# A change to a kernel

A Trainium2 kernel in raw Bass. Each change is traced through the code before it is run; then its result is given, and at the end why.

## The inputs

From the reference program:

~~~python
D_MODEL = 1024
BATCH = 1
SEQ = 128
DEPTH = 1
DEC_BATCH = 1
DEC_SEQ = 512
PAST_LEN = 256
GRID_W = 64
D_MIX = D_MODEL
D_RWKV = D_MIX // 2
D_CONV = D_MIX - D_RWKV
HEAD_DIM = 64
N_RWKV_HEADS = D_RWKV // HEAD_DIM
CONV_WIDTH = 31
LORA_W = 64
LORA_A = 64
LORA_G = 128
N_GROUPS = 4
N_EXP_PER_GROUP = 8
N_EXPERTS = N_GROUPS * N_EXP_PER_GROUP
TOP_K = 2
D_EXPERT = 256
N_MOD = 6
RMS_EPS = 1e-6
LN_EPS = 1e-5
GN_EPS = 64e-5
SHIFT_COLS = 3 * D_RWKV + LORA_W + LORA_A
IN_COLS = SHIFT_COLS + LORA_G + 2 * D_CONV
kernel_name = 'hymba_rwkv7_conformer_hmoe_diffusion_step'
~~~

The reference program's inputs, by name, type and shape:

~~~text
x_prompt: float32 [1, 128, 1024]
x_sample: float32 [1, 512, 1024]
state_rwkv: float32 [1, 1, 2, 8, 64, 64]
c: float32 [1, 1024]
c_ctx: float32 [1024]
ada_w: float32 [1, 1024, 6144]
ada_b: float32 [1, 6144]
norm1_g: float32 [1, 1024]
w_in: float32 [1, 1024, 2816]
tshift_mu: float32 [1, 2, 1664]
decay_w0: float32 [1, 2, 512]
decay_lora_b: float32 [1, 2, 64, 512]
iclr_a0: float32 [1, 2, 512]
iclr_lora_b: float32 [1, 2, 64, 512]
key_k: float32 [1, 2, 512]
key_a: float32 [1, 2, 512]
bonus_r_k: float32 [1, 2, 8, 64]
gate_lora_b: float32 [1, 128, 512]
gn_g: float32 [1, 512]
gn_b: float32 [1, 512]
conv_dw_w: float32 [1, 31, 512]
conv_dw_b: float32 [1, 512]
conv_ln_g: float32 [1, 512]
conv_ln_b: float32 [1, 512]
w_out: float32 [1, 1024, 1024]
norm2_g: float32 [1, 1024]
router_group_w: float32 [1, 1024, 4]
router_group_b: float32 [1, 4]
router_expert_w: float32 [1, 1024, 32]
router_expert_b: float32 [1, 32]
expert_w_gate: float32 [1, 32, 1024, 256]
expert_w_up: float32 [1, 32, 1024, 256]
expert_w_down: float32 [1, 32, 256, 1024]
final_norm_g: float32 [1024]
~~~

## The kernel

This version passes the check below. Parts that the changes do not touch are left out, as marked.

~~~python
from contextlib import ExitStack
import concourse.bass as bass
from concourse import mybir
F32 = mybir.dt.float32
I32 = mybir.dt.int32
U32 = mybir.dt.uint32
ALU = mybir.AluOpType
ACT = mybir.ActivationFunctionType
AX_X = mybir.AxisListType.X
P = 128
D = 1024
KD = D // P
TP, TS = 128, 512
T = TP + TS
TILES = T // P
# ... lines 16 to 68 left out
        self.eng, self.sem, self.n = eng, sem, 0
# ... lines 70 to 73 left out
    def announce(self, ins, sem, n):
        ins.then_inc(sem, 1)
        self.eng.wait_ge(sem, n)
def build(nc, ins, consts, pos, outs):
    ctx = ExitStack()
    with ctx:
        def sem(name):
            return ctx.enter_context(nc.semaphore(name))
# ... lines 82 to 84 left out
        arena = ctx.enter_context(nc.sbuf_tensor("arena", [P, ARENA], F32))
        psum = [ctx.enter_context(nc.psum_tensor(f"bank{i}", [P, 512], F32)) for i in range(8)]
# ... lines 87 to 99 left out
            def take(self, *shape):
                n = 1
                for s in shape:
                    n *= s
                off = self.at
                self.at += n
                assert self.at <= self.end, (self.at, self.end)
                return view(off, *shape)
# ... lines 108 to 113 left out
        small = keep.take(32)
        rms_eps = small[:, 31:32]
        lorab = keep.take(2, DR)
        def const(name):
            at, n = COFF[name], dict(CONSTS)[name]
            return cst[:, at:at + n] if at < NKEEP else late[:, at - NKEEP:at - NKEEP + n]
        ident, headones, ones = const("ident"), const("headones"), const("ones")
# ... lines 121 to 180 left out
        modrows = dram("modrows", [2, 6 * D])
# ... lines 182 to 207 left out
        def tok_src(i):
            return ins["x_prompt"][0] if i == 0 else ins["x_sample"][0, (i - 1) * P:i * P, :]
# ... lines 210 to 221 left out
        def ada_load(m):
# ... lines 223 to 227 left out
            if m >= 4:
# ... lines 229 to 232 left out
                sp.dma_start(adab[0:2, m % 2],
                             ins["ada_b"][0:1, m * 512:(m + 1) * 512].broadcast_to([2, 512])).then_inc(s_adab[m % 2], 16)
# ... lines 235 to 237 left out
        def sp_front():
# ... lines 239 to 242 left out
            for i in range(TILES):
                sp.dma_start(xt[:, i], tok_src(i)).then_inc(s_xt[i], 16)
# ... lines 245 to 265 left out
        def z_taken_by_scalar(chain, n):
# ... lines 267 to 290 left out
            nc.scalar.activation(dst[:, ZS:ZS + HALF - TP], lo[:, TP:HALF], ACT.Copy).then_inc(s_zeva, 1)
        def act_front():
# ... lines 293 to 317 left out
            def deviation(i):
                chain(nc.scalar.activation(small[:, 8 + i:9 + i], small[:, i:i + 1], ACT.Ln, bias=rms_eps))
                nc.scalar.activation(small[:, 16 + i:17 + i], small[:, 8 + i:9 + i], ACT.Exp, scale=-0.5).then_inc(s_std, 1)
# ... lines 321 to 336 left out
            for part in range(2):
# ... lines 338 to 340 left out
                for k in (4 * part, 4 * part + 1):
                    for c, cols in enumerate((slice(0, P), slice(P, T))):
                        ins_ = nc.scalar.activation(hT[:, k, cols], hT[:, k, cols], ACT.Identity,
                                                    bias=modcol[:, 0, 2 * k + c:2 * k + c + 1],
                                                    scale=modcol[:, 1, 2 * k + c:2 * k + c + 1])
# ... lines 346 to 498 left out
        def pe_front():
# ... lines 500 to 514 left out
            nc.tensor.transpose(psum[3][:, at:at + 16], crow[0:16, :], ident[0:16, 0:16]).then_inc(s_rowsT, 1)
# ... lines 516 to 527 left out
        placed = dram("tokens_with_positions", [TS, D])
# ... lines 529 to 634 left out
        FILLED, READ = {}, {}
# ... lines 636 to 665 left out
        def sp_mix():
            sp = nc.sync
            for ev, u, i in order("sp") + [("final", NU - 1, 0)]:
# ... lines 669 to 710 left out
                elif ev == "final":
# ... lines 712 to 724 left out
                    sp.dma_start(rb[:, 0:4], ins["router_group_b"].broadcast_to([P, 4])).then_inc(s_rw, 16)
                    sp.dma_start(rb[:, 4:36], ins["router_expert_b"].broadcast_to([P, 32])).then_inc(s_rw, 16)
# ... lines 727 to 736 left out
        def pool_mix():
# ... lines 738 to 740 left out
            for i in range(1, TILES):
                if i > 1:
                    pool.wait_ge(s_placest, 16 * (i - 1))
                pool.dma_start(tok_in, tok_src(i)).then_inc(s_sl, 16)
                pool.dma_start(pos_in, pos[(i - 1) * P:i * P, :]).then_inc(s_sl, 16)
                pool.wait_ge(s_placed, i)
                pool.dma_start(placed[(i - 1) * P:i * P, :], tok_in).then_inc(s_placest, 16)
        def act_mix(chain, events):
            act = nc.scalar
            for ev, u, i in events:
# ... lines 751 to 756 left out
                if ev == "xl":
                    act.wait_ge(s_zeva, ZDONE[12])
                    act.wait_ge(s_zevd, ZDONE[12])
                    for d in range(2):
                        for n, (off, ln, at) in enumerate([(ZP, TP, 0), (ZS, TS, TP)]):
                            seg = (d, 0, off, ln, 0)
                            c = PAR["mu"] + 13 * d + 12
                            chain.announce(nc.scalar.activation(xlora[:, d, at:at + ln], previous(zlora, seg), ACT.Copy,
                                                                scale=par[:, c:c + 1]), s_xlA, 2 * d + n + 1)
# ... lines 766 to 801 left out
                elif ev == "square":
                    act.wait_ge(s_shiftD, 3 * u + 2)
                    for n, s in enumerate(segs):
                        ins_ = nc.scalar.activation(T0[:, s[4]:s[4] + s[3]], XK[:, s[4]:s[4] + s[3]], ACT.Square,
                                                    scale=pcol("kk", s[0], s[1]))
# ... lines 807 to 842 left out
                elif ev[:-1] == "mv":
# ... lines 844 to 846 left out
                    chain.announce(nc.scalar.activation(
                        SAV[b][0:64, g0:g0 + 8, C * h:C * h + C],
                        psum[BANK[f"m{q}"]][0:64, :].rearrange("p (n c) -> p n c", c=C), ACT.Copy),
                        s_read[BANK[f"m{q}"]], read_count(u, f"m{q}"))
                elif ev[:-1] == "merge_y":
                    h = int(ev[-1])
                    wait_filled(act, u, f"y{h}")
                    chain.announce(nc.scalar.activation(
                        Y1[32:64, 16 * h:16 * h + 16, :],
                        psum[BANK[f"y{h}"]][32:64, :].rearrange("p (n t) -> p n t", t=32), ACT.Copy),
                        s_read[BANK[f"y{h}"]], read_count(u, f"y{h}"))
                elif ev[:-1] == "merge_z":
                    h = int(ev[-1])
                    wait_filled(act, u, f"z{h}")
                    chain.announce(nc.scalar.activation(
                        GM[b][0:32, 16 * h:16 * h + 16, 32:64],
                        psum[BANK[f"z{h}"]][0:32, :].rearrange("p (n t) -> p n t", t=32), ACT.Copy),
                        s_read[BANK[f"z{h}"]], read_count(u, f"z{h}"))
                elif ev == "T":
                    g, n = step_at(u, i), len(chunks(u, i))
                    act.wait_ge(s_SA, g + 1)
                    for h in range(2):
                        ins_ = nc.scalar.activation(SAV[b][0:64, i::steps(u), C * h:C * h + C],
                                                    psum[6 + h][0:64, 0:n * C].rearrange("p (n c) -> p n c", c=C),
                                                    ACT.Copy)
# ... lines 872 to 874 left out
                elif ev == "final":
                    act.wait_ge(s_slT, 2)
                    chain(nc.scalar.activation(SL[0:64, 0:4], psum[6][0:64, :].rearrange("p (a b) -> p a b", b=P),
                                               ACT.Copy))
                    chain.announce(nc.scalar.activation(SL[0:64, 4:8], psum[7][0:64, :].rearrange("p (a b) -> p a b", b=P),
                                                      ACT.Copy), s_s0, 2)
# ... lines 881 to 883 left out
        def dve_mix(chain, events):
# ... lines 885 to 887 left out
            for ev, u, i in events:
# ... lines 889 to 914 left out
                if ev == "xl":
                    dve.wait_ge(s_zeva, ZDONE[12])
                    for k, (d, off, ln, at) in enumerate([(d, *x) for d in range(2)
# ... lines 918 to 930 left out
                elif ev in ("shift_r", "shift_k", "shift_v"):
# ... lines 932 to 934 left out
                    for n, s in enumerate(segs):
# ... lines 936 to 942 left out
                elif ev in ("scan0", "scan1"):
                    for h in (int(ev[4]),):
                        wait_read(dve, u, f"lw{h}")
                        ins_ = nc.vector.tensor_tensor_scan(CS[:, 512 * h:512 * h + 512], const("scanmask"),
# ... lines 947 to 995 left out
                elif ev == "rk":
                    for n, s in enumerate(segs):
# ... lines 998 to 1003 left out
                elif ev.startswith("gram"):
                    for q in (2 * int(ev[4:]), 2 * int(ev[4:]) + 1):
                        wait_filled(dve, u, f"g{q}")
                        chain.announce(nc.vector.tensor_tensor(
                            GM[b][:, GC * (q % 2) + 4 * (q // 2):GC * (q % 2) + 4 * (q // 2) + 4, :], psum[BANK[f"g{q}"]][:, :].rearrange("p (n c) -> p n c", c=P),
                            const("gmask").unsqueeze(1).broadcast_to([P, 4, P]), ALU.mult),
                            s_read[BANK[f"g{q}"]], read_count(u, f"g{q}"))
                elif ev in ("bonus0", "bonus1"):
                    for h, part in ((int(ev[5]), halves(u)[int(ev[5])]),):
# ... lines 1013 to 1031 left out
                        for n, (y, t) in enumerate(todo_):
# ... lines 1033 to 1043 left out
                elif ev.startswith("inv") and ev[3:].isdigit():
# ... lines 1045 to 1052 left out
                    for t in range(cuts[part], cuts[part + 1], -1):
                        w = [P, t, 16 - t]
                        tmp = WTMP[:, 0:t, t:16]
                        chain(nc.vector.tensor_tensor(tmp, UL[:, 0:t, t:t + 1].broadcast_to(w),
                                                      WI[:, t:t + 1, t:16].broadcast_to(w), ALU.mult))
# ... lines 1058 to 1082 left out
                elif ev == "S":
# ... lines 1084 to 1087 left out
                    new, pc = ST[:, (i + 1) % 2, 0:n], PC[b][:, i::steps(u)].unsqueeze(2).broadcast_to([P, n, C])
# ... lines 1089 to 1107 left out
        def pe_mix(events):
            pe = nc.tensor
            for ev, u, i in events:
# ... lines 1111 to 1118 left out
                if ev == "init":
                    pe.wait_ge(s_sl, 16 * 8)
                    for a in range(8):
                        mm = nc.tensor.transpose(psum[3][:, a * C:(a + 1) * C], SL[0:64, a], ident[0:64, 0:64])
# ... lines 1123 to 1163 left out
                elif ev[:-1] in ("turn_bk", "turn_v"):
                    name = "t" if ev[:-1] == "turn_bk" else "v"
                    pe.wait_ge(s_bk if name == "t" else s_shiftD, (u + 1) * (1 if name == "t" else 3))
                    for q in (int(ev[-1]),):
                        wait_free(pe, u, f"{name}{q}")
                        for n in range(4):
                            g_ = 4 * q + n
                            src = BK[:, g_, :] if name == "t" else VP[:, g_ * C:g_ * C + P]
                            mm = nc.tensor.transpose(psum[BANK[f"{name}{q}"]][:, n * P:(n + 1) * P], src, ident)
# ... lines 1173 to 1222 left out
                elif ev == "X":
# ... lines 1224 to 1233 left out
                    for k, gc_ in enumerate(chunks(u, i)):
# ... lines 1235 to 1239 left out
                elif ev == "T":
                    g = step_at(u, i)
                    pe.wait_ge(s_XS, g + 1)
                    for k, gc_ in enumerate(chunks(u, i)):
# ... lines 1244 to 1248 left out
                elif ev == "S":
# ... lines 1250 to 1254 left out
                    for k, gc_ in enumerate(chunks(u, i)):
# ... lines 1256 to 1260 left out
                elif ev == "Y":
# ... lines 1262 to 1265 left out
                    for part in range(2):
                        for k, gc_ in enumerate(chunks(u, i)):
# ... lines 1268 to 1278 left out
                elif ev == "final":
                    pe.wait_ge(s_ST, step_at(u, 1) + 2)
                    for a in range(8):
                        mm = nc.tensor.transpose(psum[6 + a // 4][0:64, (a % 4) * P:(a % 4 + 1) * P],
                                                 ST[:, 0, a, :], ident)
# ... lines 1284 to 1288 left out
        regp = Region(wbase, low)
# ... lines 1290 to 1292 left out
        LAST_USE = {k: n for n, (_tile, _ranks) in enumerate(ROWS) for k in _ranks}
        tab = regp.take(NSLOT, 4)
        ovid = regp.take(24)
# ... lines 1296 to 1302 stand in the diff
        sq_p = regs.take(PAIRS, TP)
        regs.take(PAIRS, TP)
        assert regs.at <= unit_at + 2 * GC * C + 2 * COLS
        xtmp, xsq = view(xtmp_at, D), regs.take(D)
# ... lines 1307 to 1309 left out
        g1b, gain2 = regs.take(2, D), regs.take(2, D)
        h2 = regs.take(D)
# ... lines 1312 to 1323 left out
        x2d = dram("residual_rows", [T, D])
        slots = dram("slots", [NSLOT * P, 4], I32)
        yexp = dram("expert_rows", [2 * T, D])
        s_modb, s_conv_in = sem("mod_rows_landed"), sem("conv_landed")
# ... lines 1328 to 1331 left out
        s_cn, s_mixc = sem("conv_normed"), sem("conv_mixed")
        s_x2in = sem("residual_landed")
        s_wo, s_x2, s_h2, s_h2st = (sem(n) for n in (
            "w_out_summed", "residual_half_ready", "expert_input_ready", "expert_input_stored"))
        s_xt2, s_xTa, s_xTd, s_lg = (sem(n) for n in (
# ... lines 1337 to 1345 left out
        def sp_out():
            sp = nc.sync
            sp.wait_ge(s_placest, 16 * (TILES - 1))
            sp.wait_ge(s_Y, step_at(NU - 2, steps(NU - 2) - 1) + 1)
            for n in range(len(FIXED_EXPERTS) - 1):
# ... lines 1351 to 1358 stand in the diff
            sp.wait_ge(s_cn, 4)
# ... lines 1360 to 1366 stand in the diff
                sp.dma_start(sh2b[:, c], modrows[c:c + 1, 3 * D:4 * D].broadcast_to([P, D])).then_inc(s_modb, 16)
            sp.dma_start(late, consts[:, NKEEP:NCONST]).then_inc(s_modb, 16)
            sp.wait_ge(s_s0, 2)
            for a in range(8):
# ... lines 1371 to 1376 stand in the diff
            sp = nc.sync
            n = turn_of(i)
# ... lines 1379 to 1383 left out
            for m, name in enumerate(("expert_w_gate", "expert_w_up", "expert_w_down")):
# ... lines 1385 to 1393 left out
        def pe_out():
# ... lines 1395 to 1415 left out
            def router_rows(step):
                if step == 0:
                    pe.wait_ge(s_s0, 2)
                    pe.wait_ge(s_rw, 16 * 7)
                    nc.tensor.transpose(psum[6][:, MCOL:MCOL + 40], mrow[0:40, :], ident[0:40, 0:40]).then_inc(s_rwsum, 1)
# ... lines 1421 to 1439 left out
            for h, (lo, hi) in enumerate(HC):
# ... lines 1441 to 1445 left out
            for h, (lo, hi) in enumerate(HC):
# ... lines 1447 to 1472 left out
            def turn(q):
                i = WTILES[q]
                for h, taken in ((0, s_xTa), (1, s_xTd)):
                    pe.wait_ge(s_x2, 2 * q + h + 1)
                    if q:
                        pe.wait_ge(taken, q)
                    else:
# ... lines 1480 to 1486 stand in the diff
                if q == 0:
                    pe.wait_ge(s_rwtaken, 3)
# ... lines 1489 to 1496 left out
                mm.then_inc(s_lg, 1)
            for q, i in enumerate(WTILES):
                if i == 0:
                    pe.wait_ge(s_mixa, 5)
                for n in range(2):
                    if q >= 2:
                        pe.wait_ge(s_x2, 2 * (q - 2) + n + 1)
# ... lines 1504 to 1513 left out
                    mm.then_inc(s_wo, 1)
# ... lines 1515 to 1528 left out
        def dve_out(chain):
# ... lines 1530 to 1543 left out
            for j in range(4):
                for h, (lo, hi) in enumerate(HC):
# ... lines 1546 to 1552 left out
            for h, (lo, hi) in enumerate(HC):
# ... lines 1554 to 1585 left out
            chain.announce(nc.vector.scalar_tensor_tensor(
                gcol, mcol[:, 0:32].rearrange("p (c m k) -> p c m k", m=2, k=KD)[:, :, 1], 1.0,
                mcol[:, 32:40].unsqueeze(1).broadcast_to([P, 2, KD]), ALU.add, ALU.mult), s_rwtaken, 1)
# ... lines 1589 to 1610 left out
            dve.wait_ge(s_x2in, 16 * (TILES + 1))
            def taken(q):
                dve.wait_ge(s_xt2, 2 * q + 2)
                if q:
                    dve.wait_ge(s_lg, q)
                chain.announce(nc.vector.tensor_copy(xT[:, 4:8], psum[5][:, :].rearrange("p (k t) -> p k t", t=P)),
                             s_xTd, q + 1)
            def residual(q, n):
                i = WTILES[q]
                if q == 0 and n == 0:
                    prompt_scaled()
# ... lines 1622 to 1628 stand in the diff
            def expert_input(q):
# ... lines 1630 to 1636 stand in the diff
                                                            ALU.mult, ALU.add), s_h2, q + 1)
            def top_two(q):
                i = WTILES[q]
                im, im4 = const("expiota"), const("expiota")[:, 0:4]
                gate, group, first, second = (low4[:, n:n + 1] for n in range(4))
                dve.wait_ge(s_lg, q + 1)
                chain(nc.vector.scalar_tensor_tensor(lg, psum[6 + q % 2][:, 36 * i:36 * i + 36], small[:, 16 + i:17 + i],
# ... lines 1644 to 1647 left out
                chain(nc.vector.tensor_scalar(gexp[:, i], lg[:, 0:4], gate, None, ALU.subtract))
                chain(nc.vector.tensor_scalar(sel, const("group_of"), group, -1e30, ALU.not_equal, ALU.mult))
# ... lines 1650 to 1660 left out
                chain.announce(nc.vector.tensor_tensor(t3[:, i:i + 1], top8[:, 1:2], top8[:, 0:1], ALU.subtract), s_mx, q + 1)
# ... lines 1662 to 1664 left out
            for c in range(2):
                chain(nc.vector.tensor_tensor(rwg[:, c].rearrange("p (k e) -> p k e", e=36), rw_,
                                              gcol[:, c].unsqueeze(2).broadcast_to([P, KD, 36]), ALU.mult))
# ... lines 1668 to 1670 left out
            dve.wait_ge(s_modb, 16 * 7)
            for c in range(2):
                chain(nc.vector.scalar_tensor_tensor(gain2[:, c], gain2[:, c], 1.0, h2, ALU.add, ALU.mult))
            expert_input(0)
            for q in range(TILES - 2):
# ... lines 1676 to 1678 left out
                if q == 0:
                    dve.wait_ge(s_rwsum, 3)
                    chain.announce(nc.vector.tensor_tensor(
                        lgc, psum[6][:, LBC:LBC + 72].rearrange("p (c e) -> p c e", e=36),
                        rb.unsqueeze(1).broadcast_to([P, 2, 36]), ALU.add), s_rwtaken, 3)
# ... lines 1684 to 1696 left out
        def act_out(chain):
            act = nc.scalar
            def square(j):
                act.wait_ge(s_gd, j + 1 if j < 2 else 4 + j + 1)
                chain.announce(nc.scalar.activation(sq_y[:, j], ysum[:, j, TP:T], ACT.Square), s_gsq, 4 + j + 1)
            act_mix(chain, [("T", LAST, 0)])
            for j in range(4):
                act.wait_ge(s_gd, 2 + j + 1)
                chain.announce(nc.scalar.activation(sq_c[:, j], conv[:, j], ACT.Square), s_gsq, j + 1)
# ... lines 1706 to 1710 left out
            chain.announce(nc.scalar.activation(rstd, rstd, ACT.Exp, scale=-0.5), s_gstd, 1)
# ... lines 1712 to 1714 left out
            for pair in ((0, 1), (2, 3)):
                for j in pair:
                    act.wait_ge(s_gv, j + 2)
                    chain(nc.scalar.activation(rstd_y[:, j], rstd_y[:, j], ACT.Ln))
                    chain.announce(nc.scalar.activation(rstd_y[:, j], rstd_y[:, j], ACT.Exp, scale=-0.5), s_gstd, j + 2)
            act_mix(chain, [("final", LAST, 0)])
            for j in range(4):
                act.wait_ge(s_cn, j + 1)
                g, b_ = PAR["clg"] + j, PAR["clb"] + j
                chain.announce(nc.scalar.activation(conv[:, j], conv[:, j], ACT.Silu, bias=par[:, b_:b_ + 1],
                                                  scale=par[:, g:g + 1]), s_mixc, j + 1)
            act.wait_ge(s_gd, 9)
            chain.announce(nc.scalar.activation(sq_p, ysum[:, :, 0:TP], ACT.Square), s_gsq, 9)
            def taken(q):
                act.wait_ge(s_xt2, 2 * q + 1)
                if q:
                    act.wait_ge(s_lg, q)
                chain.announce(nc.scalar.activation(xT[:, 0:4], psum[4][:, :].rearrange("p (k t) -> p k t", t=P),
                                                  ACT.Copy), s_xTa, q + 1)
            for q, i in enumerate(WTILES):
                if q == 0:
# ... lines 1736 to 1738 left out
                    chain.announce(nc.scalar.activation(rstd_p, rstd_p, ACT.Exp, scale=-0.5), s_gstd, 6)
                if q:
                    taken(q - 1)
# ... lines 1742 to 1748 stand in the diff
                if q == TILES - 1:
# ... lines 1750 to 1756 stand in the diff
                                       routing.take(3, 32))
        kc, rank, vec = routing.take(1), routing.take(1), routing.take(3)
# ... lines 1759 to 1772 left out
        regm = Region(zbase, wbase)
        xe, xeT = regm.take(NG, D), regm.take(2, KD, P)
        hid, hidT = regm.take(2, 256), regm.take(2, 2, P)
        eo = regm.take(3, D)
# ... lines 1777 to 1783 stand in the diff
        OVB, OVX, OVP = NLOAD % NB, NTILE % NG, NSTAT % 2
        LASTP = (NSTAT + 1) % 2
# ... lines 1786 to 1808 left out
        s_et, s_eTa, s_eTd = (sem(n) for n in (
            "expert_rows_turned", "xeT_low_ready", "xeT_high_ready"))
# ... lines 1811 to 1818 stand in the diff
        def dve_route(chain):
            dve = nc.vector
# ... lines 1821 to 1830 stand in the diff
                chain(nc.vector.tensor_scalar(vals[:, at, 1], tok, float(k * T - MISS), None, ALU.add))
            dve.wait_ge(s_cnt, 1)
            chain(nc.vector.scalar_tensor_tensor(key[e_], counts[e_], 32.0, const("key_row")[e_], ALU.mult, ALU.add))
            chain(nc.vector.scalar_tensor_tensor(kc[e_], psum[4][e_, 32:33], 32.0, const("key_col")[e_], ALU.mult, ALU.add))
            chain(nc.vector.tensor_scalar(gt[e_], key[e_], kc[e_], None, ALU.is_gt))
            chain(nc.vector.tensor_reduce(rank[e_], gt[e_], AX_X, ALU.add))
            chain.announce(nc.vector.tensor_scalar(onehot[e_], const("lane_row")[e_, 0:32], rank[e_], None, ALU.is_equal),
                           s_diag, 1)
            v3 = [32, 3, 32]
            chain(nc.vector.tensor_tensor(prod[e_], onehot[e_].unsqueeze(1).broadcast_to(v3),
                                          const("rank_rows")[e_].rearrange("p (v e) -> p v e", e=32), ALU.mult))
            chain(nc.vector.tensor_reduce(vec[e_], prod[e_], AX_X, ALU.add))
            chain.announce(nc.vector.tensor_tensor(diag[e_], ident[e_, e_].unsqueeze(1).broadcast_to(v3),
                                                   vec[e_].unsqueeze(2).broadcast_to(v3), ALU.mult), s_diag, 2)
# ... lines 1845 to 1852 left out
            chain(nc.vector.tensor_tensor(pick0, oh[:, :, :, PAIR0],
                                          lane0.unsqueeze(1).broadcast_to([P, 2, TILES, 2]), ALU.mult))
            chain(nc.vector.tensor_reduce(mark0.rearrange("p (k i) -> p k i", i=TILES), pick0, AX_X, ALU.add))
            chain(nc.vector.tensor_scalar(mark0, mark0, -1.0, None, ALU.add))
            for k in range(2):
                at, sl = slice(k * TILES, (k + 1) * TILES), [P, TILES, P]
                chain.announce(nc.vector.tensor_tensor(lane_hot[:, at], const("lane_row").unsqueeze(1).broadcast_to(sl),
                                                       mark0[:, at].unsqueeze(2).broadcast_to(sl), ALU.is_equal),
# ... lines 1861 to 1866 left out
            chain(nc.vector.scalar_tensor_tensor(nti.bitcast(I32), counts, 127.0, room, ALU.add, ALU.subtract))
            chain(nc.vector.tensor_scalar(nti.bitcast(I32), nti.bitcast(I32), 7, None, ALU.arith_shift_right))
            chain(nc.vector.tensor_scalar(ntf[:, 1:33], nti.bitcast(I32), 0.0, None, ALU.max))
            chain(nc.vector.tensor_tensor_scan(ob, const("ones")[:, 0:32], ntf[:, 0:32], 0.0, ALU.mult, ALU.add))
# ... lines 1871 to 1875 left out
            chain(nc.vector.tensor_tensor(isov, in_expert, room.unsqueeze(1).broadcast_to(B5), ALU.is_ge))
            chain(nc.vector.tensor_tensor(isov, isov, back.unsqueeze(1).broadcast_to(B5), ALU.mult))
            chain(nc.vector.tensor_tensor(slot, in_expert, first.unsqueeze(1).broadcast_to(B5), ALU.add))
            chain(nc.vector.tensor_tensor(slot, slot, isov, ALU.add))
            chain(nc.vector.tensor_tensor(pick, oh, slot.unsqueeze(1).broadcast_to(four), ALU.mult))
# ... lines 1881 to 1891 left out
            for k in range(2):
                at = slice(k * TILES, (k + 1) * TILES)
                sl, st, sv = [P, TILES, P], [P, TILES, NSLOT], [P, TILES, 3, NSLOT]
                chain(nc.vector.tensor_tensor(lane_hot[:, at], const("lane_row").unsqueeze(1).broadcast_to(sl),
                                              lane_tile[:, 0, at].unsqueeze(2).broadcast_to(sl), ALU.is_equal))
                chain(nc.vector.tensor_tensor(tile_hot[:, at], const("slot_row").unsqueeze(1).broadcast_to(st),
                                              lane_tile[:, 1, at].unsqueeze(2).broadcast_to(st), ALU.is_equal))
                chain.announce(nc.vector.tensor_tensor(tile_val[:, at], tile_hot[:, at].unsqueeze(2).broadcast_to(sv),
                                                       vals[:, at].unsqueeze(3).broadcast_to(sv), ALU.mult), s_pos, k + 1)
            m_ = const("lanes")[e_, 0:1]
# ... lines 1902 to 1904 left out
            chain(nc.vector.tensor_tensor(ovc[e_], ova[e_], const("lane_row")[e_, 0:32], ALU.mult))
# ... lines 1906 to 1916 left out
        def act_route(chain):
            act = nc.scalar
            act.wait_ge(s_wo, 2 * TILES)
            for n in range(NG):
                ins_ = nc.scalar.activation(xe[:, n], ones[:, 0:1].broadcast_to([P, D]), ACT.Copy, scale=0.0)
# ... lines 1922 to 1927 left out
        def pe_route():
# ... lines 1929 to 1933 left out
            nc.tensor.matmul(in_expert, const("before"), both.rearrange("p i e -> p (i e)"), start=True, stop=False)
# ... lines 1935 to 1937 left out
            nc.tensor.matmul(psum[0][0:2, 0:32], const("lanes")[0:32, 0:2], onehot[0:32],
# ... lines 1939 to 1942 left out
            for n in range(NLANE):
                if n % TILES == 0:
                    pe.wait_ge(s_first, n // TILES + 1)
# ... lines 1946 to 1963 stand in the diff
            pe.wait_ge(s_pos, 3)
            nc.tensor.matmul(psum[7][0:2, 0:NOV], oint[0:32], ident[0:32, 0:NOV],
# ... lines 1966 to 1977 left out
        def pool_experts(chain):
# ... lines 1979 to 1981 left out
            pool.wait_ge(s_h2st, 32 * TILES)
# ... lines 1983 to 1986 left out
            pool.indirect_dma_start(out=yexp, out_offset=At(ap=tab[:, ROWS[NSTAT][0], 1:2].bitcast(U32), axis=0),
                                    in_=xe[:, NG - 1], in_offset=None,
                                    bounds_check=2 * T - 1, oob_is_err=False).then_inc(s_clear, 16)
            pool.wait_ge(s_clear, 16)
# ... lines 1991 to 1999 left out
        def sp_overflow():
            sp = nc.sync
            rounds = overflow_rounds(sp)
            free = LAST_USE[LOADS[NLOAD - NB]] + 1
            assert NSTAT - free < OVSTEP
            with sp.Fori(0, rounds) as i:
                sp.wait_ge(s_edown, i * OVSTEP + free)
                e = sp.value_load(ovid[0:1, bass.ds(i, 1)].bitcast(I32), min_val=0, max_val=NEXP - 1)
                for j, name in enumerate(("expert_w_gate", "expert_w_up", "expert_w_down")):
# ... lines 2009 to 2013 left out
            sp.dma_start(x2e, x2d.rearrange("(i p) d -> p i d", p=P)).then_inc(s_fg, 16)
            sp.dma_start(fgain, ins["final_norm_g"].rearrange("(o n) -> o n", o=1).broadcast_to([P, D])
                         ).then_inc(s_fg, 16)
            sp.wait_ge(s_escat[0], rounds * 16 + 16 * (OV_SCATTERS + 1))
            sp.wait_ge(s_escat[1], 16 * (NSTAT // 2))
        def pool_overflow():
            pool = nc.gpsimd
            rounds = overflow_rounds(pool)
            last_token, last_row = pool.to_reg(T - 1), pool.to_reg(2 * T - 1)
            with pool.Fori(0, rounds) as i:
# ... lines 2024 to 2036 left out
                                        bounds_check=last_row, oob_is_err=False).then_inc(s_escat[0], 16)
            scatter(pool, NSTAT - 2)
# ... lines 2039 to 2045 stand in the diff
        def pe_overflow():
            pe = nc.tensor
            rounds = overflow_rounds(pe)
            with pe.Fori(0, rounds) as i:
# ... lines 2050 to 2052 left out
                for c in range(KD):
                    mm = nc.tensor.transpose(psum[c // 4][:, (c % 4) * P:(c % 4 + 1) * P], xe[:, OVX, c::KD], ident)
# ... lines 2055 to 2065 left out
                for c in range(2):
                    mm = nc.tensor.transpose(psum[4][:, c * P:(c + 1) * P], hid[:, OVP, c::2], ident)
# ... lines 2068 to 2077 left out
            pe.wait_ge(s_eTa, rounds + NSTAT)
            pe.wait_ge(s_eTd, rounds + NSTAT)
            for c in range(KD):
                mm = nc.tensor.transpose(psum[c // 4][:, (c % 4) * P:(c % 4 + 1) * P], xe[:, NSTAT % NG, c::KD], ident)
            mm.then_inc(s_et, 1)
            pe.wait_ge(s_eTa, rounds + (NSTAT + 1))
            pe.wait_ge(s_eTd, rounds + (NSTAT + 1))
# ... lines 2085 to 2093 left out
            pe.wait_ge(s_hid, rounds + (NSTAT + 1))
            pe.wait_ge(s_hT, rounds + NSTAT)
            for c in range(2):
                mm = nc.tensor.transpose(psum[4][:, c * P:(c + 1) * P], hid[:, LASTP, c::2], ident)
            mm.then_inc(s_ht, 1)
            pe.wait_ge(s_hT, rounds + (NSTAT + 1))
            pe.wait_ge(s_eod, rounds + NSTAT)
# ... lines 2101 to 2110 left out
        def act_overflow():
            act = nc.scalar
            rounds = overflow_rounds(act)
            with act.Fori(0, rounds) as i:
                act.wait_ge(s_et, i * OVSTEP + (NSTAT + OVSTEP))
                act.wait_ge(s_gu, i + NSTAT)
                nc.scalar.activation(xeT[:, OVP, 0:4], psum[0][:, :].rearrange("p (k t) -> p k t", t=P),
                                     ACT.Copy).then_inc(s_eTa, 1)
                act.wait_ge(s_gu, i + (NSTAT + 1))
                nc.scalar.activation(hid[:, OVP], psum[2 + OVP][:, 0:256], ACT.Silu).then_inc(s_silu2, 1)
            act.wait_ge(s_et, rounds * OVSTEP + (NSTAT + 1))
            nc.scalar.activation(xeT[:, LASTP, 0:4], psum[0][:, :].rearrange("p (k t) -> p k t", t=P),
                                 ACT.Copy).then_inc(s_eTa, 1)
            act.wait_ge(s_gu, rounds + (NSTAT + 1))
            nc.scalar.activation(hid[:, LASTP], psum[2 + LASTP][:, 0:256], ACT.Silu).then_inc(s_silu2, 1)
        def dve_overflow():
            dve = nc.vector
            rounds = overflow_rounds(dve)
            with dve.Fori(0, rounds) as i:
# ... lines 2130 to 2135 left out
                nc.vector.tensor_copy(hidT[:, OVP], psum[4][:, 0:256].rearrange("p (k t) -> p k t", t=P)).then_inc(s_hT, 1)
                dve.wait_ge(s_rtab, i * 16 + 16)
# ... lines 2138 to 2144 stand in the diff
                nc.vector.scalar_tensor_tensor(eo[:, 2, 512:1024], psum[6][:, :], rtab[:, 2:3], eo[:, 2, 512:1024],
                                               ALU.mult, ALU.mult).then_inc(s_eod, 1)
            dve.wait_ge(s_et, rounds * OVSTEP + (NSTAT + 1))
            nc.vector.tensor_copy(xeT[:, LASTP, 4:8], psum[1][:, :].rearrange("p (k t) -> p k t", t=P)).then_inc(s_eTd, 1)
            dve.wait_ge(s_silu2, rounds + (NSTAT + 1))
            nc.vector.tensor_tensor(hid[:, LASTP], hid[:, LASTP], psum[2 + LASTP][:, 256:512], ALU.mult).then_inc(s_hid, 1)
            dve.wait_ge(s_ht, rounds + (NSTAT + 1))
            nc.vector.tensor_copy(hidT[:, LASTP], psum[4][:, 0:256].rearrange("p (k t) -> p k t", t=P)).then_inc(s_hT, 1)
# ... lines 2153 to 2159 stand in the diff
            nc.vector.scalar_tensor_tensor(eo[:, 0, 512:1024], psum[6][:, :], w, eo[:, 0, 512:1024], ALU.mult, ALU.mult
                                           ).then_inc(s_eod, 1)
# ... lines 2162 to 2164 left out
        def column_tiles(n):
            ranks = ROWS[n][1]
            w = P // len(ranks)
            return [(slice(w * j, w * j + w), ebuf[turn_of(LOADS.index(k)) % NB]) for j, k in enumerate(ranks)]
        def pe_experts():
            pe = nc.tensor
            def turn(n):
# ... lines 2172 to 2175 left out
                for c in range(KD):
                    mm = nc.tensor.transpose(psum[c // 4][:, (c % 4) * P:(c % 4 + 1) * P], xe[:, n % NG, c::KD], ident)
# ... lines 2178 to 2194 left out
            def down(n):
# ... lines 2196 to 2198 left out
                for c in range(2):
                    mm = nc.tensor.transpose(psum[4][:, c * P:(c + 1) * P], hid[:, n % 2, c::2], ident)
                mm.then_inc(s_ht, 1)
# ... lines 2202 to 2209 stand in the diff
                for h in range(2):
                    for c in range(2):
# ... lines 2212 to 2222 left out
        def act_experts(chain):
            act = nc.scalar
            def turned(n):
                act.wait_ge(s_et, n + 1)
                if n >= 2:
# ... lines 2228 to 2240 stand in the diff
            for n in range(NSTAT):
                act.wait_ge(s_gu, n + 1)
# ... lines 2243 to 2245 left out
        def dve_experts(chain):
# ... lines 2247 to 2252 left out
                             s_eTd, n + 1)
            def gains(n):
# ... lines 2255 to 2261 stand in the diff
                dve.wait_ge(s_edown, n + 1)
                w = tab[:, ROWS[n][0], 2:3]
# ... lines 2264 to 2267 left out
            def last_marks():
                chain(nc.vector.tensor_copy(last_at, tab[:, ROWS[NSTAT][0], 0:1].bitcast(I32)))
                for i in range(TILES):
                    chain(nc.vector.tensor_scalar(last_hot[:, i], const("lane_row"), float(P * i), last_at,
# ... lines 2272 to 2289 left out
        def sp_end():
            sp = nc.sync
            for i in range(TILES):
                for k, dst in enumerate((ya, yb)):
# ... lines 2294 to 2298 left out
        def pe_end():
            pe = nc.tensor
            rounds = overflow_rounds(pe)
            def second(i):
# ... lines 2303 to 2305 left out
                for h in range(2):
                    nc.tensor.matmul(psum[2 * (i % 2) + h][:, :], ident, yb[:, i, 512 * h:512 * h + 512],
                                     start=True, stop=False)
            def last(i):
# ... lines 2310 to 2312 left out
                mm.then_inc(s_ysum, 1)
            second(0)
            second(1)
            pe.wait_ge(s_eod, rounds + (NSTAT + 1))
            last(0)
            last(1)
            for i in range(2, TILES):
                second(i)
# ... lines 2321 to 2327 stand in the diff
                chain(nc.vector.tensor_tensor(x2e[:, i, 0:512], x2e[:, i, 0:512], psum[2 * (i % 2)][:, :], ALU.add))
                chain.announce(nc.vector.tensor_tensor(x2e[:, i, 512:D], x2e[:, i, 512:D], psum[2 * (i % 2) + 1][:, :],
                                                       ALU.add), s_xf, i + 1)
            residual(0)
            for i in range(TILES):
# ... lines 2333 to 2336 left out
                chain.announce(nc.vector.scalar_tensor_tensor(y, x2e[:, i], small[:, 16 + i:17 + i], fgain,
                                                            ALU.mult, ALU.mult), s_fout, i + 1)
        def act_end(chain):
            act = nc.scalar
            nc.scalar.preload_act_table_set("natural_log_exp_and_others")
            for i in range(TILES):
                act.wait_ge(s_xf, i + 1)
                chain(nc.scalar.activation(fsq, x2e[:, i], ACT.Square, scale=D ** -0.5, accum_out=small[:, i:i + 1]))
                chain(nc.scalar.activation(small[:, 8 + i:9 + i], small[:, i:i + 1], ACT.Ln, bias=rms_eps))
                chain.announce(nc.scalar.activation(small[:, 16 + i:17 + i], small[:, 8 + i:9 + i], ACT.Exp, scale=-0.5),
                               s_std, 2 * TILES + i + 1)
        @block.sync
        def _(sp):
            sp_front()
# ... lines 2351 to 2359 stand in the diff
            experts_load(NB - 1)
            for n in range(NB, NLOAD):
# ... lines 2362 to 2399 left out
def _constants():
# ... lines 2401 to 2403 left out
    c["ident"] = np.eye(P)
# ... lines 2405 to 2411 left out
    c["lanes"] = np.tile(i[:, None], (1, 8)) + 128.0 * np.arange(8)[None]
# ... lines 2413 to 2416 left out
    for tile, ranks in reversed(ROWS):
        rows = P // len(ranks)
        for j, k in enumerate(ranks):
# ... lines 2420 to 2422 left out
    for at, e in enumerate(FIXED_EXPERTS):
# ... lines 2424 to 2464 left out
~~~

## The check

Each version is built for the chip and then run in the instruction-level simulator with its race detector on. The run must end, and the outputs must be finite and agree with the reference within bounds. A version can fail by a data race, a semaphore race, a deadlock, NaN or inf, wrong values, a read of memory that it has not written, or a refusal by the build. The simulator fills memory that was never written with NaN and refuses most reads of bytes that still belong to an earlier tile. The race detector takes semaphore waits and drains, with what follows from them, as order. Queue order serves between TensorE's matmuls and transposes, except in the row-tile case below; on another engine it does not order a compute instruction's write after an earlier compute instruction's read, whatever the distance. It also counts as data races, when nothing orders them, two engines on one PSUM bank and 32-partition quadrant, reads included; two matmuls from different row tiles of one tiling mode into one bank and quadrant; and two Pool instructions in which different Q7 cores both read or both write the same 16 partitions, the cores being counted from each operand's start partition. A wait on an engine's compute instruction covers its earlier compute instructions. Most reads of SBUF or PSUM bytes last written under another tensor's name are refused, padding included.

## Change 1, to the kernel above

~~~diff
--- before.py
+++ after.py
@@ -1296,7 +1296,8 @@
         eid = regp.take(32)
         late = regp.take(NCONST - NKEEP)
         after_late = regp.at
-        x2, sh2b = regp.take(TILES, D), regp.take(2, D)
+        x2_all, sh2b = regp.take(TILES, D), regp.take(2, D)
+        x2 = [x2_all[:, (i - 1) % TILES] for i in range(TILES)]
         regs = Region(low, ebuf[2])
         conv = regs.take(4, CT)
         xtmp_at = regs.at
@@ -1351,8 +1352,8 @@
                 experts_load(n)
             sp.wait_ge(s_gvar, 5)
             for i in (1, 2, 3):
-                sp.dma_start(x2[:, i], placed[(i - 1) * P:i * P, :]).then_inc(s_x2in, 16)
-            sp.dma_start(x2[:, 0], tok_src(0)).then_inc(s_x2in, 16)
+                sp.dma_start(x2[i], placed[(i - 1) * P:i * P, :]).then_inc(s_x2in, 16)
+            sp.dma_start(x2[0], tok_src(0)).then_inc(s_x2in, 16)
             sp.wait_ge(s_Y, step_at(NU - 1, 2))
             for c in (1, 0):
                 sp.dma_start(g1b[:, c], modrows[c:c + 1, 2 * D:3 * D].broadcast_to([P, D])).then_inc(s_x2in, 16)
@@ -1360,7 +1361,7 @@
             for c in (1, 0):
                 sp.dma_start(gain2[:, c], modrows[c:c + 1, 4 * D:5 * D].broadcast_to([P, D])).then_inc(s_modb, 16)
             sp.wait_ge(s_mixa, 1)
-            sp.dma_start(x2[:, 4], placed[3 * P:4 * P, :]).then_inc(s_modb, 16)
+            sp.dma_start(x2[4], placed[3 * P:4 * P, :]).then_inc(s_modb, 16)
             sp.dma_start(h2, ins["norm2_g"].broadcast_to([P, D])).then_inc(s_modb, 16)
             sp.wait_ge(s_mixa, PAIRS)
             for c in (1, 0):
@@ -1371,6 +1372,12 @@
                 sp.dma_start(outs["new_state"][0, 0, a // 4, 2 * (a % 4):2 * (a % 4) + 2].rearrange("h v k -> v h k"),
                              SL[0:64, a].rearrange("v (h k) -> v h k", h=2)).then_inc(s_finst, 16)
             sp.wait_ge(s_finst, 128)
+        def gain_rows_load():
+            sp = nc.sync
+            sp.wait_ge(s_h2st, 32 * 2)
+            sp.dma_start(gain_first, modrows[0:1, 5 * D:6 * D].broadcast_to([P, D])).then_inc(s_fg, 16)
+            sp.wait_ge(s_wo, 2 * TILES)
+            sp.dma_start(gain_step, modrows[1:2, 5 * D:6 * D].broadcast_to([P, D])).then_inc(s_fg, 16)
         def turn_of(i):
             return i if i < NEXP - len(ROWS[NTILE - 1][1]) else i + 1
         def experts_load(i):
@@ -1480,7 +1487,7 @@
                         pe.wait_ge(s_mixa, 5)
                     for k in range(4):
                         mm = nc.tensor.transpose(psum[4 + h][:, k * P:(k + 1) * P],
-                                                 x2[:, i, (4 * h + k) * P:(4 * h + k + 1) * P], ident)
+                                                 x2[i][:, (4 * h + k) * P:(4 * h + k + 1) * P], ident)
                     mm.then_inc(s_xt2, 1)
             def logits(q):
                 i = WTILES[q]
@@ -1622,7 +1629,7 @@
                 o = slice(n * 512, n * 512 + 512)
                 dve.wait_ge(s_wo, 2 * q + n + 1)
                 chain(nc.vector.tensor_tensor(xtmp[:, o], psum[2 * ((q + 1) % 2) + n][:, :], g1b[:, int(i > 0), o], ALU.mult))
-                chain.announce(nc.vector.tensor_tensor(x2[:, i, o], x2[:, i, o], xtmp[:, o], ALU.add), s_x2, 2 * q + n + 1)
+                chain.announce(nc.vector.tensor_tensor(x2[i][:, o], x2[i][:, o], xtmp[:, o], ALU.add), s_x2, 2 * q + n + 1)
             def row_scale(q):
                 i = WTILES[q]
                 dve.wait_ge(s_std, TILES + q + 1)
@@ -1630,7 +1637,7 @@
                 i = WTILES[q]
                 if q:
                     dve.wait_ge(s_h2st, 32 * q)
-                chain(nc.vector.tensor_tensor(h2, x2[:, i], gain2[:, int(i > 0)], ALU.mult))
+                chain(nc.vector.tensor_tensor(h2, x2[i], gain2[:, int(i > 0)], ALU.mult))
                 if q < TILES - 1:
                     row_scale(q)
                 chain.announce(nc.vector.scalar_tensor_tensor(h2, h2, small[:, 16 + i:17 + i], sh2b[:, int(i > 0)],
@@ -1742,7 +1749,7 @@
                 if q == TILES - 1:
                     taken(q)
                 act.wait_ge(s_x2, 2 * q + 2)
-                chain(nc.scalar.activation(xsq, x2[:, i], ACT.Square, scale=D ** -0.5, accum_out=small[:, i:i + 1]))
+                chain(nc.scalar.activation(xsq, x2[i], ACT.Square, scale=D ** -0.5, accum_out=small[:, i:i + 1]))
                 chain(nc.scalar.activation(small[:, 8 + i:9 + i], small[:, i:i + 1], ACT.Ln, bias=rms_eps))
                 chain.announce(nc.scalar.activation(small[:, 16 + i:17 + i], small[:, 8 + i:9 + i], ACT.Exp, scale=-0.5),
                                s_std, TILES + q + 1)
@@ -1750,7 +1757,7 @@
                     act_route(chain)
                 act.wait_ge(s_h2, q + 1)
                 act.dma_start(h2d[i * P:(i + 1) * P, :], h2).then_inc(s_h2st, 16)
-                act.dma_start(x2d[i * P:(i + 1) * P, :], x2[:, i]).then_inc(s_h2st, 16)
+                act.dma_start(x2d[i * P:(i + 1) * P, :], x2[i]).then_inc(s_h2st, 16)
         NLANE = 2 * TILES
         routing = Region(zbase + 6 * D + 512, wbase)
         key, gt, onehot, prod, diag = (routing.take(32), routing.take(32), routing.take(32), routing.take(3, 32),
@@ -1777,7 +1784,6 @@
         rtab = regm.take(4)
         last_at, last_hot = regm.take(1), regm.take(TILES, P)
         gain_step, gain_first = regm.take(D), view(ebuf[NB - 1] - D, D)
-        take_first, take_step = regm.take(P), regm.take(P)
         assert after_late <= ebuf[NB - 1] - D
         NSTAT = NTILE - 1
         NLOAD = NEXP - len(ROWS[NSTAT][1])
@@ -1811,8 +1817,8 @@
         s_gu, s_silu2, s_hid, s_ht, s_hT, s_edown, s_eod = (sem(n) for n in (
             "gate_up_summed", "gate_silu_done", "hidden_ready", "hidden_turned", "hiddenT_ready", "down_summed",
             "expert_out_ready"))
-        s_ysum, s_gain, s_clear, s_acc, s_grow = (sem(n) for n in (
-            "last_rows_summed", "row_gains_ready", "last_rows_cleared", "first_rows_added", "gain_rows_spread"))
+        s_ysum, s_gain, s_clear, s_acc = (sem(n) for n in (
+            "last_rows_summed", "row_gains_ready", "last_rows_cleared", "first_rows_added"))
         s_ovgo = sem("overflow_dma_may_start")
         s_fg, s_xf, s_fout = sem("final_gains_landed"), sem("final_sum_ready"), sem("final_ready")
         from concourse.bass import IndirectOffsetOnAxis as At
@@ -1821,10 +1827,6 @@
             e_ = slice(0, 32)
             counts, in_expert = psum[4][:, 0:32], psum[5][:, 0:32 * TILES].rearrange("p (i e) -> p i e", e=32)
             tok = const("lanes")[:, 0:TILES]
-            two = [2, P]
-            chain(nc.vector.tensor_scalar(take_step[0:2], const("lanes")[0:2, 0:1].broadcast_to(two), 2.0, -1.0, ALU.mult, ALU.add))
-            chain.announce(nc.vector.tensor_scalar(take_first[0:2], const("lanes")[0:2, 0:1].broadcast_to(two), -1.0, 1.0,
-                                                   ALU.mult, ALU.add), s_gain, 1)
             for k in range(2):
                 at = slice(k * TILES, (k + 1) * TILES)
                 chain(nc.vector.tensor_scalar(vals[:, at, 0], tok, float(-MISS), None, ALU.add))
@@ -1946,18 +1948,9 @@
                 mm = nc.tensor.matmul(psum[1][:, 0:2], lane_hot[:, n], vals[:, n, 0:2],
                                       start=(n == 0), stop=(n == NLANE - 1))
             mm.then_inc(s_rows0, 1)
-            pe.wait_ge(s_fg, 16)
-            pe.wait_ge(s_gain, 1)
             for n in range(NLANE):
                 if n % TILES == 0:
                     pe.wait_ge(s_pos, n // TILES + 1)
-                    if n:
-                        pe.wait_ge(s_gain, 2)
-                    take = take_step if n else take_first
-                    for h in range(2):
-                        mm = nc.tensor.matmul(psum[5 + h][:, :], take[0:2], gain_step[0:2, 512 * h:512 * h + 512],
-                                              start=True, stop=True)
-                    mm.then_inc(s_grow, 1)
                 mm = nc.tensor.matmul(psum[3][:, 0:3 * NSLOT], lane_hot[:, n], tile_val[:, n].rearrange("p v s -> p (v s)"),
                                       start=(n == 0), stop=(n == NLANE - 1))
             mm.then_inc(s_tabsum, 1)
@@ -2039,7 +2032,7 @@
             scatter(pool, NSTAT - 1)
         def pool_end(chain):
             pool = nc.gpsimd
-            pool.wait_ge(s_fg, 48)
+            pool.wait_ge(s_fg, 64)
             for i in range(TILES):
                 pool.wait_ge(s_fin_in[i], XT_FRONT[i] + 32)
                 chain.announce(nc.gpsimd.tensor_tensor(x2e[:, i], x2e[:, i], ya[:, i], ALU.add), s_acc, i + 1)
@@ -2138,7 +2131,7 @@
                 dve.wait_ge(s_escat[0], i * 16 + 16 * OV_SCATTERS)
                 nc.vector.scalar_tensor_tensor(eo[:, 2], gain_step, rtab[:, 3:4], gain_first, ALU.mult, ALU.add
                                                ).then_inc(s_gain, 1)
-                dve.wait_ge(s_gain, i + 4)
+                dve.wait_ge(s_gain, i + 1)
                 dve.wait_ge(s_edown, i * OVSTEP + (NSTAT + OVSTEP))
                 nc.vector.scalar_tensor_tensor(eo[:, 2, 0:512], psum[5][:, :], rtab[:, 2:3], eo[:, 2, 0:512],
                                                ALU.mult, ALU.mult)
@@ -2153,7 +2146,7 @@
             dve.wait_ge(s_escat[0], rounds * 16 + 16 * (OV_SCATTERS + 1))
             nc.vector.scalar_tensor_tensor(eo[:, 0], gain_step, tab[:, ROWS[NSTAT][0], 3:4], gain_first, ALU.mult, ALU.add
                                            ).then_inc(s_gain, 1)
-            dve.wait_ge(s_gain, rounds + 4)
+            dve.wait_ge(s_gain, rounds + 1)
             dve.wait_ge(s_edown, rounds * OVSTEP + (NSTAT + 1))
             w = tab[:, ROWS[NSTAT][0], 2:3]
             nc.vector.scalar_tensor_tensor(eo[:, 0, 0:512], psum[5][:, :], w, eo[:, 0, 0:512], ALU.mult, ALU.mult)
@@ -2202,8 +2195,6 @@
                 pe.wait_ge(s_hT, n + 1)
                 if n:
                     pe.wait_ge(s_eod, n)
-                else:
-                    pe.wait_ge(s_gain, 3)
                 for k in ROWS[n][1]:
                     i = LOADS.index(k)
                     pe.wait_ge(s_edw[i % NB], 16 * (i // NB + 1))
@@ -2228,13 +2219,6 @@
                     act.wait_ge(s_gu, n - 1)
                 chain.announce(nc.scalar.activation(xeT[:, n % 2, 0:4], psum[0][:, :].rearrange("p (k t) -> p k t", t=P),
                                                   ACT.Copy), s_eTa, n + 1)
-            for n, row in enumerate((gain_first, gain_step)):
-                act.wait_ge(s_grow, n + 1)
-                for h in range(2):
-                    ins_ = nc.scalar.activation(row[:, 512 * h:512 * h + 512], psum[5 + h][:, :], ACT.Copy)
-                    if h == 0:
-                        chain(ins_)
-                chain.announce(ins_, s_gain, n + 2)
             turned(0)
             act.wait_ge(s_tab, 1)
             act.dma_start(slots.rearrange("(p a) b -> p a b", p=P), tab.bitcast(I32)).then_inc(s_slotst, 16)
@@ -2255,7 +2239,8 @@
                 if n >= 2:
                     dve.wait_ge(s_escat[n % 2], 16 * (n // 2))
                 if n == 0:
-                    dve.wait_ge(s_gain, 3)
+                    dve.wait_ge(s_fg, 32)
+                    chain(nc.vector.tensor_tensor(gain_step, gain_step, gain_first, ALU.subtract))
                 chain(nc.vector.scalar_tensor_tensor(eo[:, n % 2], gain_step, tab[:, ROWS[n][0], 3:4], gain_first,
                                                      ALU.mult, ALU.add))
             def out(n):
@@ -2321,7 +2306,7 @@
                 last(i)
         def dve_end(chain):
             dve = nc.vector
-            dve.wait_ge(s_fg, 48)
+            dve.wait_ge(s_fg, 64)
             def residual(i):
                 dve.wait_ge(s_ysum, i + 1)
                 dve.wait_ge(s_acc, i + 1)
@@ -2351,9 +2336,9 @@
             sp_mix()
             sp_out()
             experts_load(len(FIXED_EXPERTS) - 1)
+            gain_rows_load()
             sp.wait_ge(s_ids, 1)
             sp.wait_ge(s_h2st, 32 * TILES)
-            sp.dma_start(gain_step[0:2], modrows[:, 5 * D:6 * D]).then_inc(s_fg, 16)
             for n in range(len(FIXED_EXPERTS), NB - 1):
                 experts_load(n)
             sp.wait_ge(s_gat[0], 16)
~~~

### Trace

**1. The diff, hunk by hunk.**
- `x2` becomes a list over `x2_all`, with tile i in slot (i-1)%5.
- The `x2` uses follow: SP loads, PE `turn`, DVE `residual` and `expert_input`, ACT Square, and the ACT store to `x2d`.
- New `gain_rows_load`: two broadcast DMAs from `modrows` into `gain_first` and `gain_step`, on `s_fg`.
- `take_first`, `take_step` and `s_grow` go.
- The DVE take writes, the PE spreads into `psum[5]` and `psum[6]`, and the ACT copies out of them go.
- `pool_end` and `dve_end` wait for `s_fg` 64.
- The overflow and final waits on `s_gain` become `i + 1` and `rounds + 1`.
- PE `down(0)` loses `s_gain` 3.
- DVE `gains(0)` waits for `s_fg` 32 and subtracts in place.
- SP calls `gain_rows_load()` and drops the two-partition load.

**2. Slots of x2.** Tile 0 maps to (-1)%5 = 4, and tiles 1, 2, 3, 4 map to 0, 1, 2, 3. This is one-to-one over the same 5·D floats, so space does not grow. `x2[i][:, o]` selects 512 columns, and the PE slice `(4*h+k)*P` runs from 0 to 1023 inside D. For h=1, k=3 it is 896:1024. Each DMA destination is [128, 1024]. Tile 4 is written by `sp.dma_start(x2[4], ...)` after `s_mixa` 1, into slot 3, which no other tile uses. The view is under the same arena name. Shapes and values hold.

**3. Arithmetic of the gains.** Formerly, partition p of `take_step` held 2p-1, so the matmul gave row1 - row0. `take_first` held 1-p, giving row0. Now `gain_first` is row 0 broadcast, and `gain_step` is row 1 with row 0 subtracted. The expression `gain_step * tab[..., 3:4] + gain_first` is unchanged. The `n == 0` branch does the subtraction once, before the first use. Both inputs are SBUF, start at partition 0 and have width D, which is legal for VectorE. `chain` makes the next DVE instruction wait, which is needed since the Trainium skill states that the DRAIN does not make a same-engine read-after-write safe. The later overflow uses read the already subtracted row, as they should.

**4. `s_fg` by hand.** `gain_first` gives 16 and `gain_step` gives 32. `x2e` and `fgain` give 48 and 64. The end waits on 64 demand all four. Could the DVE wait for 32 be met by `x2e` or `fgain` while a gain row is in flight? Those two are issued in `sp_overflow`, after the expert loads and the printed `s_edown` waits. `down(1)` waits for `s_eod` 1, and `eod` 1 follows `gains(0)`, hence `s_fg` 32. At the first wait only two DMAs can have incremented, and 32 is their full sum, so partial counts cannot mislead it.

**5. `s_gain` by hand.** The take writes gave 1 and the two ACT copies gave 2 and 3. All three are gone. Overflow trip 0 raises it to 1 and waits for 1. Trip i raises it to i+1 and waits for i+1. After `rounds` trips the last op gives `rounds + 1`, which is what is waited for. With rounds = 1 it is 2 against 2. Every printed increment is on DVE, so the count is consistent.

**6. Removed PE waits.** Banks 5 and 6 are no longer written by spreads or read by ACT. Is `down(0)` now ordered after the DVE reads of `in_expert` in `psum[5]`? It waits for `s_hT` 1, and DVE increments that after its routing program, with those reads before it and chained. Bank 6's latest earlier readers, the logits in `top_two`, also precede routing on DVE. No ACT access to these banks remains here. The `tabsum` loop still waits for `s_pos` 1 at n=0 and 2 at n=5, and `psum[3]` starts at n=0. For ACT's `xeT` write, `turned(0)` waits for `s_et` 1. PE raises it in `pe_experts`, after its routing instructions, so the lost `s_grow` wait is not what ordered it.

**7. `gain_first` over old bytes.** It lies at `ebuf[NB - 1] - D`, at or above `after_late`, hence possibly over low slots of `x2`. The wait is `s_h2st` 64. Each tile gives 32 (the `h2` and `x2` stores). A third `h2` cannot be announced before 64, because `expert_input(2)` waits for `32 * 2`. So 64 means the first two entries of `WTILES` have both stores landed. Their ACT Square and DVE product precede the stores through `s_std` and `s_h2`. The SP load order 1, 2, 3, 0, 4 fits tiles 1 and 2, in slots 0 and 1, being first, though the `WTILES` line is left out.

**8. Are PE's transposes of those tiles ordered too?** `turn(0)` raises `s_xt2` to 2. ACT's `taken(0)` waits for 1 only and precedes the second store. DVE's `taken(0)` waits for 2, so it covers both halves if it comes before `expert_input(1)`. `turn(1)` needs the same from DVE's `taken(1)`, unless `gain_first` touches only slot 0. The loop body that fixes this order and the value of `ebuf` are left out. No printed line shows a conflict, and the rotation moves the late tile 0 away from the low slots.

**9. `gain_step` over old bytes.** It is in the z region at (NG+6)·1024 + 645 floats from `zbase`. Its load waits for `s_wo` 10, so all w_out matmuls are complete. Routing begins at 6·1024 + 512 and could reach that offset, since its end is left out. In the former version ACT filled all of `gain_step` while PE still read `lane_hot` and `tile_val`, so those two are disjoint from it. The take rows behind it lived through all of routing. Only an early temporary could overlap, and temporaries such as `key` and `onehot` are taken at the low end. No printed evidence of overlap appears.

**10. Source rows and progress.** `modrows` columns 5D:6D now are read earlier, after `s_h2st` 64. SP already reads `modrows` columns 2D to 5D earlier in its queue. The store waits are left out. Could SP block? `s_wo` 10 needs only inputs SP issued before, including `x2[4]`, `g1b` and `modb`, and the fixed expert loads precede it. No cycle forms.

**11. Forecast.** Counts, values and banks agree. The riskiest new access is the `gain_first` DMA over `x2` slots, closed for its store readers by `sp.wait_ge(s_h2st, 32 * 2)`. The PE readers and the routing extent leave some chance of a data race. A pass is the more likely result.

Verdict before the run: it passes the check (chance of passing: 75 in 100).

### Result

The version failed with a data race.

~~~text
RaceCondition: Single-core race (core 0)
WRITE(arena) without proper synchronization with prior op READ(arena) which is DVE instruction #831, but this WRITE is only synchronized with DVE instructions through #825. The current op is SDMA packets on HWDGE queue of SP (qSPDynamicHW) engines 0,1,2,3,4,5,6,7,8,9,10,11,12,13,14,15 (#160 on engine 0).
Prior Instruction I-4337 : DVE TensorTensor wait:S[head_deviation]>=1 out=[dt.float32@arena_set+24445:[[53200, 128], [1, 655]]] in=[dt.float32@arena_set+24445:[[53200, 128], [1, 655]], dt.float32@arena_set+19441:[[53200, 128], [1, 655]]] op=AluOpType.mult  update:S[conv_normed]++1
Current Instruction I-318 :  SP DMACopy out=[dt.float32@arena_set+19399:[[53200, 128], [1, 1024]]] in=[dt.float32@in_x_prompt_set:[[1024, 128], [1, 1024]]] queue=qSPDynamicHW mode=Copy oob_is_err=True cce_op=AluOpType.bypass single_packet=False ant_dge_precooked=True  update:S[residual_landed]+=16
~~~

## Trying a fix

The current op, the SP DMA from `in_x_prompt` on `residual_landed`, is `sp.dma_start(x2[0], tok_src(0))`. The rotation `(i - 1) % TILES` puts tile 0 in slot 4: floats 19399 to 20422 per partition, so `x2_all` starts at 15303. The prior op, DVE #831, reads 19441 to 20095 there as its second factor, then raises `conv_normed` to 4. The DMA is issued after `s_gvar` 5, which covers DVE only through #825. Before the change slot 4 held tile 4, loaded behind `s_cn` 4 and `s_mixa` 1; the slot of tile 0 moved while its load stayed early. A repair must issue slot 4 after those waits. Exchanging the load times of tiles 0 and 4 supplies this, keeps the rotation and both semaphore totals, and leaves the early residual loads early.

~~~diff
--- before.py
+++ after.py
@@ -1352,7 +1352,6 @@
                 experts_load(n)
             sp.wait_ge(s_gvar, 5)
-            for i in (1, 2, 3):
+            for i in (1, 2, 3, 4):
                 sp.dma_start(x2[i], placed[(i - 1) * P:i * P, :]).then_inc(s_x2in, 16)
-            sp.dma_start(x2[0], tok_src(0)).then_inc(s_x2in, 16)
             sp.wait_ge(s_Y, step_at(NU - 1, 2))
             for c in (1, 0):
@@ -1362,5 +1361,5 @@
                 sp.dma_start(gain2[:, c], modrows[c:c + 1, 4 * D:5 * D].broadcast_to([P, D])).then_inc(s_modb, 16)
             sp.wait_ge(s_mixa, 1)
-            sp.dma_start(x2[4], placed[3 * P:4 * P, :]).then_inc(s_modb, 16)
+            sp.dma_start(x2[0], tok_src(0)).then_inc(s_modb, 16)
             sp.dma_start(h2, ins["norm2_g"].broadcast_to([P, D])).then_inc(s_modb, 16)
             sp.wait_ge(s_mixa, PAIRS)
~~~

Slots 0 to 3 are again filled early and slot 4 late, as in the passing version. `s_x2in` still totals 96 and `s_modb` 112, and the first SP wait on `s_placest` covers all positioned rows, tile 4 included. Tile 0 now relies on the DVE wait for `s_modb` 112, which likely precedes its residual. The main remaining risk is the new `gain_first` load: it may overwrite a low slot that a PE transpose still reads, a race the first fault could have hidden. Chance of passing: 77 in 100.

The patched version failed with a data race.

~~~text
RaceCondition: Single-core race (core 0)
WRITE(arena) without proper synchronization with prior op READ(arena) which is PE instruction #2924, but this WRITE is only synchronized with PE instructions through #2907. The current op is SDMA packets on HWDGE queue of SP (qSPDynamicHW) engines 0,1,2,3,4,5,6,7,8,9,10,11,12,13,14,15 (#181 on engine 0).
Prior Instruction I-9255 :  PE Matmult wait:S[xT_low_ready]>=1 out=[dt.float32@bank4_set:[[512, 128], [1, 128]]] in=[dt.float32@arena_set:[[53200, 128], [1, 128]], dt.float32@arena_set+16327:[[53200, 128], [1, 128]]] start_tensor_calc=True stop_tensor_calc=True is_transpose=True tile_size=(128, 128) tile_position=(0, 0) 
[cut]
~~~

### A second try, on top of the first

The first fault is gone; another, which it hid, now shows. The prior op is a PE transpose of 128 floats from 16327. With `x2_all` at 15303 that is slot 1, tile 2, k = 0 of the first half in `turn`. The message is cut before its current op; the SP write is likely the new `gain_first` load, placed below `ebuf[NB - 1]`. Its `s_h2st` 64 needs ACT's square and DVE's `expert_input`, neither of which waits for `turn(1)`. So the write is covered through PE #2907, but not through #2924. The repair must order the load after that read. `turn(1)` raises `s_xt2` to 3 and 4, so waiting for 4 covers all its reads and, by PE queue order, those of `turn(0)`. The stores remain covered by `s_h2st`.

~~~diff
--- before.py
+++ after.py
@@ -1375,4 +1375,5 @@
             sp = nc.sync
             sp.wait_ge(s_h2st, 32 * 2)
+            sp.wait_ge(s_xt2, 4)
             sp.dma_start(gain_first, modrows[0:1, 5 * D:6 * D].broadcast_to([P, D])).then_inc(s_fg, 16)
             sp.wait_ge(s_wo, 2 * TILES)
~~~

Waiting for `s_xt2` 4 closes PE's reads of slots 0 and 1. Later increments come from the same PE queue, after the counted ones, so the semaphore is safe. `turn(1)` needs only loads that SP issued earlier, so no cycle is apparent. Space is unchanged. Two risks remain on left-out lines: `gain_first` could reach slot 2 if `ebuf` lies higher, and `gain_step` could overlap routing temporaries. A pass is more likely than another hidden race. Chance of passing: 77 in 100.

The patched version passed the check.

The run confirms both parts: the exchanged loads removed the first race and `sp.wait_ge(s_xt2, 4)` the second. The second message was cut before its write, so that this write was the `gain_first` load is inferred: the added wait stands directly before that load, and it removed the race. The run does not show how far `gain_first` reaches, and the version was not run on a chip. The first try said that slot 4 must be issued after both waits; the message shows only that the write must follow the DVE read that `s_cn` counts, and no run shows whether `s_mixa` 1 is needed as well. That the `s_gvar` wait is what covers DVE through #825 rests on left-out lines. The patch cures both faults. It gives up tile 0's early load and any overlap of the `gain_first` load with `turn(1)`.

## Why change 1 failed

A DMA write must be ordered after the last reader of its bytes, and after every engine that reads them. The Trainium skill's overview gives the ground: engines run in parallel and synchronise only through semaphores.

Before the change, `sp.wait_ge(s_cn, 4)` and `sp.wait_ge(s_mixa, 1)` stood before the load of the last slot, and the first of them covers the DVE read that the message names. For the second fault, the completion of these stores by itself shows nothing about PE's reads of tile 2 in `turn(1)`.

On a chip the DMA may land first, and the convolution would be scaled by prompt values: harm, depending on timing.

The trace in hindsight. Step 2 went wrong. "This is one-to-one over the same 5·D floats" settled only that tiles do not collide with each other. It assumed that every slot becomes free at the same time. No step compared the old and new wait per slot.

Step 8 counted the rotation as a help, since it "moves the late tile 0 away from the low slots". That holds for the low slots, but the same move put tile 0's early load on slot 4, which the step did not follow up. It did ask the right question about PE's `turn(1)`, and named the case in which the gap would not matter: "unless `gain_first` touches only slot 0". The second run showed that the gap was real, with a read in slot 1. Leaving the question open with "No printed line shows a conflict" was not proof of order. Step 11 rightly named the `gain_first` DMA as a risk, but missed the load of tile 0, which raced first.

To carry over. When tiles are renumbered over a buffer whose slots are filled at different times, list for each physical slot the waits before its first write, before and after the change. A slot whose load moves ahead of a wait needs its earlier readers found again. When a new DMA reuses a slot, list its readers on every engine: a wait that covers the stores does not by itself cover the others.
